# A change to a kernel

A Trainium2 kernel in raw Bass. Each change is traced through the code before it is run; then its result is given, and at the end why.

## The inputs

From the reference program:

~~~python
D_MODEL = 1024
BATCH = 1
SEQ = 128
DEPTH = 1
DEC_BATCH = 1
DEC_SEQ = 128
PAST_LEN = 128
GRID_W = 64
D_S5 = 768
S5_H = 16
N_S5_GROUPS = D_S5 // S5_H
S5_STATE = 64
D_FNET = D_MODEL - D_S5
N_FNET_GROUPS = 4
FNET_GW = D_FNET // N_FNET_GROUPS
N_EXPERTS = 32
TOP_K = 4
D_FF = D_MODEL
SWIGLU_LIMIT = 7.0
SWIGLU_ALPHA = 1.702
RMS_EPS = 1e-6
DT_MIN = 1e-3
DT_MAX = 1e-1
POS_TEMP = 10000.0
kernel_name = 'hymba_s5_fnet_moe_diffusion_step'
_drawn_inputs = setup_inputs
def setup_inputs(seed: int = 0) -> dict:
    key = jax.random.key(seed)
    ks = jax.random.split(key, 32)
    f32 = jnp.float32
    def nrm(k, shape, scale):
        return scale * jax.random.normal(k, shape, f32)
    G, P, H, E, D = N_S5_GROUPS, S5_STATE, S5_H, N_EXPERTS, D_MODEL
    lam_im = jnp.broadcast_to(jnp.pi * jnp.arange(P, dtype=f32), (DEPTH, 2, G, P)) + nrm(ks[7], (DEPTH, 2, G, P), 0.01)
    return {
        'x_prompt': nrm(ks[0], (BATCH, SEQ, D), 1.0),
        'x_sample': nrm(ks[1], (DEC_BATCH, DEC_SEQ, D), 1.0),
        'c': nrm(ks[2], (DEC_BATCH, D), 1.0),
        'state_s5_re': nrm(ks[3], (DEC_BATCH, DEPTH, 2, G, P), 0.3),
        'state_s5_im': nrm(ks[4], (DEC_BATCH, DEPTH, 2, G, P), 0.3),
        'c_ctx': nrm(ks[5], (D,), 1.0),
        'w_ada': nrm(ks[6], (DEPTH, D, 6 * D), D ** -0.5),
        'b_ada': nrm(ks[8], (DEPTH, 6 * D), 0.01),
        'norm1_g': 1.0 + nrm(ks[9], (DEPTH, D), 0.02),
        'w_in': nrm(ks[10], (DEPTH, D, D), D ** -0.5),
        's5_lam_re': -0.5 + nrm(ks[11], (DEPTH, 2, G, P), 0.01),
        's5_lam_im': lam_im,
        's5_log_dt': jax.random.uniform(ks[12], (DEPTH, 2, G), f32, math.log(DT_MIN), math.log(DT_MAX)),
        's5_b_re': nrm(ks[13], (DEPTH, 2, G, P, H), (2 * H) ** -0.5),
        's5_b_im': nrm(ks[14], (DEPTH, 2, G, P, H), (2 * H) ** -0.5),
        's5_c_re': nrm(ks[15], (DEPTH, 2, G, H, P), (2 * P) ** -0.5),
        's5_c_im': nrm(ks[16], (DEPTH, 2, G, H, P), (2 * P) ** -0.5),
        's5_d': nrm(ks[17], (DEPTH, D_S5), 1.0),
        's5_w_glu': nrm(ks[18], (DEPTH, D_S5, D_S5), D_S5 ** -0.5),
        'w_fnet': nrm(ks[19], (DEPTH, N_FNET_GROUPS, FNET_GW, FNET_GW), FNET_GW ** -0.5),
        'w_out': nrm(ks[20], (DEPTH, D, D), D ** -0.5),
        'norm2_g': 1.0 + nrm(ks[21], (DEPTH, D), 0.02),
        'w_router': nrm(ks[22], (DEPTH, D, E), D ** -0.5),
        'b_router': nrm(ks[23], (DEPTH, E), 0.01),
        'w_gate': nrm(ks[24], (DEPTH, E, D, D_FF), D ** -0.5),
        'b_gate': nrm(ks[25], (DEPTH, E, D_FF), 0.01),
        'w_up': nrm(ks[26], (DEPTH, E, D, D_FF), D ** -0.5),
        'b_up': nrm(ks[27], (DEPTH, E, D_FF), 0.01),
        'w_down': nrm(ks[28], (DEPTH, E, D_FF, D), D_FF ** -0.5),
        'b_down': nrm(ks[29], (DEPTH, E, D), 0.01),
        'norm_f_g': 1.0 + nrm(ks[30], (D,), 0.02),
    }
def setup_inputs(seed=0):
    import zlib
    import numpy as np
    out = dict(_drawn_inputs(seed))
    spreads = {}
    factors = {'s5_lam_re': 3.835,
     'b_router': 3.139,
     'b_gate': 8.0,
     'b_up': 8.0,
     'b_down': 8.0,
     'norm_f_g': 2.764}
    for name, (base, spread) in spreads.items():
        noise = np.random.default_rng([zlib.crc32(name.encode()), seed]).standard_normal(out[name].shape)
        drawn = base * np.exp(spread * noise) if base else spread * noise
        out[name] = __import__('jax').numpy.asarray(drawn.astype(out[name].dtype))
    for name, factor in factors.items():
        out[name] = (out[name] * factor).astype(out[name].dtype)
    return out
~~~

## The kernel

This version passes the check below. Parts that the changes do not touch are left out, as marked.

~~~python
import math
from contextlib import ExitStack
import numpy as np
import concourse.bass as bass
from concourse import mybir
F32 = mybir.dt.float32
BF16 = mybir.dt.bfloat16
I32 = mybir.dt.int32
ALU = mybir.AluOpType
ACT = mybir.ActivationFunctionType
AX = mybir.AxisListType
P = 128
D = 1024
L = 128
KD = D // P
CH = 4
NC = L // CH
G = 48
NP = G // 2
HS = 16
ST = 64
DS5 = G * HS
NCT = DS5 // P
TC = 2 * NC
# ... lines 25 to 28 left out
HALF = 512
QU = D // 4
MODW = 256
# ... lines 32 to 37 left out
NSLOT = 12
SCRATCH = 1024
_C = {}
# ... lines 41 to 46 left out
def constant_tile(w_fnet):
# ... lines 48 to 52 left out
    ssel = np.zeros((P, P))
# ... lines 54 to 92 left out
def laid_out(x):
# ... lines 94 to 111 left out
    down = x['w_down'].reshape(1, NE, 4, P, 2, D).transpose(0, 1, 3, 2, 4, 5).reshape(1, NE, D, D)
    return [("constants", constant_tile(x['w_fnet'])), ("positions", position_table()),
            ("tokens", token_rows(x['x_prompt'][0], x['x_sample'][0])), ("params", params), ("b", bt), ("c", ct),
            ("rows", rows), ("skip", skip.reshape(2, HS, NP * HS)), ("w_ada", w_ada), ("w_in5", by_partition(x['w_in'][0][:, :DS5], KD)),
            ("w_inf", by_partition(x['w_in'][0][:, DS5:], KD)),
            ("w_glu", by_partition(w_glu, NCT)), ("w_out", by_partition(w_out, KD)),
            ("biases", np.tile(biases, (3, 1))), ("w_router", by_partition(x['w_router'][0], KD)),
            ("b_router", x['b_router']), ("w_gate", x['w_gate']), ("w_up", x['w_up']), ("w_down", down),
            ("norm_f_g", np.tile(x['norm_f_g'], (P, 1)))]
def build(nc, cst_d, pos_d, x_d, params_d, b_d, c_d, rows_d, skip_d, w_ada, w_in5, w_inf, w_glu, w_out, biases, w_router,
          b_router, w_gate, w_up, w_down, norm_f_g, y_prompt, y_sample, new_re, new_im):
    ctx = ExitStack()
    with ctx:
        BASE = 128 + SCRATCH
        SLOT = 4 * D * 4
        RING = BASE
        A_OFF = RING + 3 * SLOT
        B_OFF = A_OFF + 25344
        C_OFF = B_OFF + 24576
        W_OFF = C_OFF + 24576
        D_OFF = W_OFF + 18432
        U_OFF = D_OFF + 30720
        X_OFF = RING + 11 * SLOT
        HT_OFF = X_OFF + 8192
        F_OFF = RING + NSLOT * SLOT
        def at(name, off, shape, dt=F32):
            n = int(np.prod(shape[1:])) * (2 if dt == BF16 else 4)
            assert off + n <= 229344, name
            return nc.alloc_sbuf_tensor_at(name, shape, dt, offset=off)
        ring = [at(f"ring{i}", RING + i * SLOT, [P, 4, D]) for i in range(NSLOT)]
# ... lines 142 to 147 stand in the diff
        pos = at("pos", B_OFF + 12288, [P, 2, D])
        h_tok = at("h_tok", B_OFF + 12288, [P, 2, D])
        uc = at("uc", B_OFF + 12288, [64, G, CH, HS])
        KK = at("KK", B_OFF, [P, 5, NP, HS])
        ufT = at("ufT", B_OFF + 7680, [P, 2, 2, L])
        Zs = at("Zs", B_OFF + 9728, [P, 2, 2, 256])
        braw = at("braw", B_OFF, [96, 3, D])
# ... lines 155 to 159 left out
        w5 = at("w5", RING, [P, KD, DS5])
        wfn = at("wfn", RING + KD * DS5 * 4, [P, KD, D - DS5])
        rb = at("rb", RING, [P, 3, D])
        h_mid = at("h_mid", RING + 12288, [P, D])
        bb = at("bb", W_OFF, [P, 2, G, 3, HS])
        wglu = at("wglu", W_OFF, [P, NCT, DS5])
        ca = at("ca", D_OFF, [P, 2, 5, G, HS])
        wout = at("wout", RING + SLOT, [P, KD, D])
        U = at("U", U_OFF, [P, NP, TC])
        scan_p = at("scan_p", U_OFF + 6144, [P, 2, 2 * G])
        x_tok = at("x_tok", X_OFF, [P, 2, D])
        sc = at("sc", HT_OFF, [P, 16, G])
        Ap = at("Ap", HT_OFF + 3072, [P, 2, 5, G])
        P4 = at("P4", HT_OFF + 4992, [P, 2, CH, G])
        hT = at("hT", HT_OFF, [P, KD, 256])
        ycT = at("ycT", HT_OFF, [P, KD, 256])
        PT = at("PT", F_OFF, [P, 256])
        Fj = at("Fj", F_OFF + 1024, [P, 2, CH, G])
        Aj = at("Aj", F_OFF + 2560, [P, 2, CH, G])
# ... lines 179 to 184 stand in the diff
        CO = F_OFF + 8192 + 6144
        cst = at("cst", CO, [P, CW])
        CB = CO + _C["triu"][0] * 4
        otmp = at("otmp", CO + _C["ccbd"][0] * 4, [P, HALF])
        selT = at("selT", CB, [P, 2 * P])
        Xs = at("Xs", CB + 1024, [P, QU])
# ... lines 191 to 194 left out
        MD = CO + CW * 4
        mod = at("mod", MD, [P, 6 * MODW])
# ... lines 197 to 202 left out
        modT2 = at("modT2", CB + 1536, [P, 2, KD, 2])
# ... lines 204 to 206 left out
        wrs = at("wrs", MD, [P, KD, 2, NE])
        GA = MD + 6 * MODW * 4
        fso = at("fso", GA + 1856, [G, 2, P])
        gains = at("gains", GA, [P, 2, MODW])
# ... lines 211 to 227 left out
        wrt = at("wrt", GA + 3584 + 224, [P, KD, NE])
# ... lines 229 to 232 left out
        gfs = at("gfs", RING + HOME[0][0][0] * SLOT, [P, D])
        yo = at("yo", RING + SLOT, [P, 2, D])
        sq_end = at("sq_end", RING + SLOT + 8192, [P, 4, HALF])
        def C(name, rows=slice(None)):
            a, b = _C[name]
            return cst[rows, a:b]
        ps = ctx.enter_context(nc.psum_tensor("ps", [P, 8, HALF], F32))
        mods_dram = nc.dram_tensor("mod_rows_kept", [2, 3, D], F32, kind="Internal").ap()
        S = {}
        def sem(name):
            if name not in S:
                S[name] = ctx.enter_context(nc.semaphore(name))
# ... lines 245 to 252 stand in the diff
        for n_, k_ in STAGES:
            first[n_] = len(bank_of)
            for i_ in range(k_ if isinstance(k_, int) else len(k_)):
                b_ = len(bank_of) % NB if isinstance(k_, int) else k_[i_]
                bank_of.append(b_)
                turn_of.append(uses[b_])
                uses[b_] += 1
        bank_full = sem("bank_full")
        bank_drained = [sem(f"bank_drained{b}") for b in range(8)]
        def bank(stage, i=0):
            return ps[:, bank_of[first[stage] + i], :]
        def claim(pe, stage, i=0):
            n = first[stage] + i
            if turn_of[n]:
                pe.wait_ge(bank_drained[bank_of[n]], turn_of[n])
            return bank(stage, i)
        def filled(eng, stage, i=0):
            eng.wait_ge(bank_full, first[stage] + i + 1)
            return bank(stage, i)
        def drained(ins, stage, i=0):
            ins.then_inc(bank_drained[bank_of[first[stage] + i]], 1)
        def emptied(eng, stage, i=0):
            n = first[stage] + i
            eng.wait_ge(bank_drained[bank_of[n]], turn_of[n] + 1)
        OUT = [[ps[:, dq, tau * QU:(tau + 1) * QU] for dq in range(4)] for tau in range(2)]
        def out_half(h):
# ... lines 279 to 296 stand in the diff
        def mod_bank(j):
            b, col = ((5, 0), (7, 0), (6, 0), (6, 1), (7, 0), (5, 0))[j]
            return ps[:, b, col * MODW:(col + 1) * MODW]
        block = ctx.enter_context(nc.Block())
        def tok_rows(j, s):
            b = (j % 2) * 64 + s * 32
            return slice(b, b + 32), j // 2
# ... lines 304 to 316 left out
        def tile_of(turn, m, k):
            a, b = HOME[turn][m]
            return (ring[a] if k < 4 else ring[b])[:, k % 4] if apart(turn, m) else pairs[a][:, k]
        def whole(w):
            return w.rearrange("(p k) c -> p (k c)", k=KD)
# ... lines 322 to 330 left out
        def _(sp):
            def load(dst, src, s):
                sp.dma_start(dst, src).then_inc(sem(s), 16)
            def early(unit):
                h, turn = early_home[unit], early_turn[unit]
                if turn:
                    sp.wait_ge(early_used[h], turn)
                sp.dma_start(early_tile(unit)[:, :, :].rearrange("p k c -> p (k c)"), w_ada[unit[0], unit[1]])\
                    .then_inc(early_in[h], 16)
            load(PT[:, :], params_d, "params_in")
            load(cst[:, :], cst_d, "cst_in")
            load(x_tok[:, :, :].rearrange("p t d -> p (t d)"), x_d, "x_in")
            sp.wait_ge(sem("cleared"), 1)
            for j in range(2):
                load(pos[64 * j + 32:64 * j + 64, :, :].rearrange("p t d -> p (t d)"), pos_d[j], "pos_in")
            early((1, 0))
            early((1, 1))
            load(Bt[:, :, :, :].rearrange("p r g h -> p (r g h)"), b_d, "b_in")
            sp.wait_ge(sem("cleared"), 4)
# ... lines 350 to 360 stand in the diff
                load(skip[r0:r0 + 16, :, :].rearrange("p k h -> p (k h)"), skip_d[g2], "skip_in")
            load(wrt[:, :, :].rearrange("p k e -> p (k e)"), w_router, "route_in")
            sp.wait_ge(early_used[SPARE], 1)
# ... lines 364 to 370 stand in the diff
            for unit in ((4, 1), (5, 0), (5, 1)):
                early(unit)
            sp.wait_ge(sem("KK_ready"), 4)
            for jj in range(CH):
                lags(sp, 1, jj, 0, jj, 1, 5 - jj, "T_in")
# ... lines 376 to 379 left out
            load(wglu[:, :, :].rearrange("p k c -> p (k c)"), w_glu, "wglu_in")
            sp.wait_ge(bank_full, first["yf"] + 1)
            load(brt[:, :], b_router, "route_in")
            sp.wait_ge(sem("T_in"), 16 * N_T)
            sp.wait_ge(sem("T_half_in"), 16 * N_T)
            load(braw[:, :, :].rearrange("p n d -> p (n d)"), biases, "braw_in")
            for i in (1, 2):
                sp.wait_ge(early_used[i], seen[i])
            load(wout[:, :, :].rearrange("p k c -> p (k c)"), w_out, "wout_in")
# ... lines 389 to 393 left out
            def load_half(w, turn, b):
                sp.dma_start(ring[HOME[turn][2][b]][:, :, :].rearrange("p k c -> p (k c)"), half(w, b))\
# ... lines 396 to 401 left out
            sp.wait_ge(early_used[0], seen[0])
# ... lines 403 to 406 left out
            sp.wait_ge(bank_full, first["y"] + 3)
            prefetch(0, 0)
            sp.wait_ge(sem("bias_ready"), 1)
            sp.wait_ge(bank_full, first["zT"] + 3)
# ... lines 411 to 414 left out
            sp.wait_ge(bank_full, first["o3"] + 1)
# ... lines 416 to 419 left out
            sp.wait_ge(bank_full, first["lg1"] + 1)
# ... lines 421 to 456 left out
            for k in range(4):
                sp.dma_start(ring[HOME[1][2][1]][:, k, :],
# ... lines 459 to 464 left out
        def loc_out(copy, b, i, d):
            kb, r, g2 = i // 4, i // 2 % 2, i % 2
            at0, rows = g2 * G + 16 * kb, slice(64 * d, 64 * d + 64)
            chunks = b[rows].rearrange("p (c x) -> p c x", x=16)
            return copy(SL[rows, 1:NC + 1, r, at0:at0 + 16], chunks[:, ::-1, :] if d else chunks)
        def uc_out(copy, b, tau, n, jj):
            return copy(uc[:, 24 * n:24 * n + 24, 2 * tau + jj, :],
                        b[64 * jj:64 * jj + 64, 0:384].rearrange("p (g h) -> p g h", h=HS))
        def zt_out(copy, b, kb):
            return copy(zT[:, 2 * kb:2 * kb + 2, :].rearrange("p g (j x) -> p j g x", j=CH),
                        b.rearrange("p (j g x) -> p j g x", j=CH, g=2))
        def one_stream(a, s):
            return a.rearrange("p (a s c) -> p a s c", s=2, c=NC)[:, :, s, :]
        def state_rows(copy, t, d):
            rows = slice(64 * d, 64 * d + 64)
            chunks = slice(NC - 1 - t, NC - 5 - t if t < NC - 4 else None, -1) if d else slice(t, t + 4)
            return copy(SC[rows, :, :, :, :].rearrange("p r g k (s c) -> p (r g k s) c", c=NC)[:, :, chunks],
                        SL[rows, t:t + 4, :, :].rearrange("p t r x -> p (r x) t"))
        @block.gpsimd
        def _(pool):
            pool.memset(pos[:, :, :], 0.0).then_inc(sem("cleared"), 1)
# ... lines 486 to 493 stand in the diff
            for g2 in range(2):
                r0 = 64 * g2 + 32
                pool.tensor_tensor(KK[r0:r0 + 16, 0, :, :], KK[r0:r0 + 16, 0, :, :], skip[r0:r0 + 16, :, :], ALU.add)\
                    .then_inc(sem("skip_added"), 1)
            for jj in range(CH):
# ... lines 499 to 504 left out
            pool.tensor_tensor(mod[:, 4 * MODW:5 * MODW], mod[:, 4 * MODW:5 * MODW], gains[:, 1, :], ALU.mult)\
                .then_inc(sem("gs2_ready"), 1)
            pool.wait_ge(sem("mT_ready"), 1)
            for s in range(2):
                pool.tensor_tensor(wrs[:, :, s, :], wrt[:, :, :], modT2[:, 1, :, s].unsqueeze(2).broadcast_to([P, KD, NE]),
                                   ALU.mult).then_inc(sem("wrs_ready"), 1)
            pool.wait_ge(sem("rb_in"), 16 * 4)
            for tau in range(2):
                if tau:
                    pool.wait_ge(sem("h2_ready"), 2)
                    for b_ in range(2):
                        h = slice(b_ * HALF, (b_ + 1) * HALF)
# ... lines 517 to 521 left out
                for b_ in range(2):
                    pool.wait_ge(sem("hr_ready"), 2 if tau == 0 else 3 + b_)
                    h = slice(b_ * HALF, (b_ + 1) * HALF)
                    natural = lambda a: a.rearrange("p (r kk k) -> p r kk k", kk=4, k=2)
                    by_k = h2[:, tau, :].rearrange("p (kk r k) -> p r kk k", kk=4, k=2)[:, 64 * b_:64 * b_ + 64]
                    pool.tensor_tensor(by_k, natural(h_mid[:, h]), natural(rb[:, 1, h]), ALU.add)\
# ... lines 528 to 532 left out
        def _(pe):
            ident = C("ident")
# ... lines 535 to 537 left out
            def full(ins):
                ins.then_inc(bank_full, 1)
            def mod_half(j, b_):
                out = mod_bank(j)
                w = early_wait(pe, (j, b_))
                for k in range(4):
# ... lines 544 to 555 stand in the diff
                for q in range(4):
                    ins = pe.matmul(out[32 * q:32 * q + 32, :], ident[:, 32 * q:32 * q + 32], mod[:, j * MODW:(j + 1) * MODW],
                                    start=False, stop=True, skip_group_check=True)
                ins.then_inc(sem("mod_filled"), 1)
            def gt_bank(r, stage, i, at):
                b = claim(pe, stage, i)
                for n in range(4):
                    k = 4 * at + n
                    ins = tr(b[:, n * P:(n + 1) * P], gm[:, r, 2 * k:2 * k + 2, :, :].rearrange("p g j h -> p (g j h)"))
                full(ins)
            def turn_rows(b, j):
                for k in range(2):
                    c0 = j * MODW + k * P
                    ins = tr(b[:, k * P:(k + 1) * P], mod[:, c0:c0 + P])
                return ins
            pe.wait_ge(sem("cst_in"), 16)
            b = claim(pe, "m12")
            for t in range(2):
                wf = C("wfbd")[:, t * P:(t + 1) * P]
                pe.matmul(b[:, t * 256:t * 256 + P], C("ccbd"), wf, start=True, stop=True)
                ins = pe.matmul(b[:, t * 256 + P:(t + 1) * 256], C("nscbd"), wf, start=True, stop=True)
            full(ins)
            pe.wait_ge(sem("cs_ready"), 1)
            mod_half(1, 0)
            mod_half(1, 1)
            pe.wait_ge(sem("h_ready"), 2)
            for i in range(4):
                b = claim(pe, "hT", i)
                for k in range(2):
                    for tau in range(2):
# ... lines 586 to 619 stand in the diff
                b = claim(pe, "U", i)
                for n in range(8):
# ... lines 622 to 627 stand in the diff
            for kb in range(3):
                for r in range(2):
                    banks = [claim(pe, "loc", 4 * kb + 2 * r + g2) for g2 in range(2)]
                    for n in range(8):
                        k = 8 * kb + n
                        for g2 in range(2):
                            rows = slice(64 * g2, 64 * g2 + 64)
                            o = banks[g2].rearrange("p (c n s) -> p n s c", n=8, s=2)
                            ins = pe.matmul(o[:, n], GT[rows, r, k, :], U[rows, k, :].rearrange("p (s c) -> p s c", c=NC),
                                            start=True, stop=True)
                            if n == 7:
                                full(ins)
            mod_half(2, 1)
            mod_half(3, 0)
            pe.wait_ge(sem("wfn_in"), 16)
            b = claim(pe, "uf")
            for t in range(2):
                for k in range(KD):
                    ins = pe.matmul(b[:, t * 256:(t + 1) * 256], wfn[:, k, t * P:(t + 1) * P], hT[:, k, :],
                                    start=(k == 0), stop=(k == KD - 1))
            full(ins)
            mod_half(3, 1)
# ... lines 650 to 652 left out
            m12 = cst[:, _C["ccbd"][0]:_C["ccbd"][0] + 512]
            for s in range(2):
                b = claim(pe, "Z", s)
# ... lines 656 to 710 left out
            turn_rows(ps[:, 7, 256:512], 4).then_inc(sem("mT_full"), 1)
# ... lines 712 to 721 left out
            pe.matmul(ps[0:2, 6, 0:NE], C("ones", slice(0, 1))[:, 0:2], brt[:, :], start=False, stop=True,
                      skip_group_check=True).then_inc(sem("lgr_full"), 1)
# ... lines 724 to 798 left out
            def gather(r):
                pe.wait_ge(sem("sel_ready"), r + 1)
                for tau in range(2):
                    for dq in range(4):
                        ins = pe.matmul(pX[32 * dq:32 * dq + 32, :], sel[:, tau, :],
                                        h2[:, tau, dq * QU:(dq + 1) * QU], start=(tau == 0), stop=(tau == 1),
                                        skip_group_check=True)
# ... lines 806 to 836 left out
            def expert_round(R, pair, turn, last=False, bound=None):
# ... lines 838 to 873 left out
                for k in range(KD):
# ... lines 875 to 878 left out
                    for dq in range(4):
                        ins = pe.matmul(pY[32 * dq:32 * dq + 32, :], actT[:, k % 2, (k // 2) * 32:(k // 2) * 32 + 32],
                                        tile_of(turn, 2, k)[:, dq * QU:(dq + 1) * QU], start=False, stop=(k == KD - 1),
                                        skip_group_check=True)
                    if k % 4 == 3:
                        ins.then_inc(unit_used[2 + k // 4], 1)
            for bb_ in range(8):
                if uses[bb_]:
                    pe.wait_ge(bank_drained[bb_], uses[bb_])
# ... lines 888 to 906 left out
        def _(act):
            def copy_signal(dst, src, stage, i, s):
                drained(act.copy(dst, src), stage, i)
                emptied(act, stage, i)
                act.sem_inc(sem(s), 1)
# ... lines 912 to 918 left out
            act.wait_ge(sem("pos_added"), 1)
            for tau in range(2):
                act.activation(h_tok[:, tau, :], x_tok[:, tau, :], ACT.Square, scale=D ** -0.5, accum_out=ss[:, tau:tau + 1])\
                    .then_inc(sem("ss_ready"), 1)
            act.wait_ge(sem("ss_ready"), 2)
            act.activation(ss[:, 4:6], ss[:, 0:2], ACT.Sqrt, bias=EPS).then_inc(sem("rms_ready"), 1)
            act.wait_ge(sem("powers"), 1)
            act.copy(P4[0:64, :, :, :], Ap[0:64, :, 3::-1, :]).then_inc(sem("P4_ready"), 1)
            act.copy(P4[64:128, :, :, :], Ap[64:128, :, 0:4, :]).then_inc(sem("P4_ready"), 1)
            act.wait_ge(sem("rs_ready"), 1)
            for tau in range(2):
                act.mul(h_tok[:, tau, :], x_tok[:, tau, :], ss[:, 6 + tau:7 + tau]).then_inc(sem("h_ready"), 1)
            copy_signal(cst[:, _C["ccbd"][0]:_C["ccbd"][0] + 512], filled(act, "m12"), "m12", 0, "m12_ready")
            act.copy(Aj[0:64, :, :, :], Ap[0:64, :, 1:5, :]).then_inc(sem("tables_laid"), 1)
            act.copy(Aj[64:128, :, :, :], Ap[64:128, :, 4:0:-1, :]).then_inc(sem("tables_laid"), 1)
            def per_stream(a):
                return a.rearrange("p (k g) -> p g k", g=2).unsqueeze(3).broadcast_to([P, 2, NP, 2])
            def a4(x, r):
                return a4c[:, x, r, :].rearrange("p (g k s) -> p g k s", g=2, s=2)
            act.copy(a4(0, 0), per_stream(Ap[:, 0, 4, :])).then_inc(sem("tables_laid"), 1)
# ... lines 939 to 984 stand in the diff
                copy_signal(U[:, 8 * i:8 * i + 8, :], b.rearrange("p (k x) -> p k x", x=TC), "U", i, "U_ready")
            for i in range(12):
                loc_out(act.copy, filled(act, "loc", i), i, 0).then_inc(sem("loc_ready_act"), 1)
            def mod_sum(j):
                act.wait_ge(sem("mod_filled"), max(j, 3) + 1)
                act.activation(mod[:, j * MODW:(j + 1) * MODW], mod_bank(j), ACT.Identity, bias=1.0 if j == 4 else 0.0)\
                    .then_inc(sem("mod_sums"), 1)
            act.wait_ge(sem("ca_ready"), 1)
            b = filled(act, "uf")
            for t in range(2):
                ins = act.copy(ufT[:, t, :, :].rearrange("p s (j c) -> p s j c", c=NC),
                               b[:, t * 256:(t + 1) * 256].rearrange("p (j s c) -> p s j c", s=2, c=NC))
            drained(ins, "uf")
            emptied(act, "uf")
            act.sem_inc(sem("ufT_ready"), 1)
            def lay_states(t, halves=(0, 1)):
                act.wait_ge(sem("state"), t + 3)
                for d in halves:
                    state_rows(act.copy, t, d).then_inc(sem("states_laid"), 1)
            lay_states(0)
            for s in range(2):
                b = filled(act, "Z", s)
                copy_signal(Zs[:, s, :, :], b.rearrange("p (t x) -> p t x", x=256), "Z", s, "Zs_ready")
            for i in range(4):
                b = filled(act, "K", i)
                copy_signal(KK[:, :, 6 * i:6 * i + 6, :].rearrange("p m k h -> p k m h"),
                            b[:, 0:480].rearrange("p (k m h) -> p k m h", m=5, h=HS), "K", i, "KK_ready")
# ... lines 1012 to 1024 left out
            for kb in range(3):
                b = filled(act, "y", kb)
                drained(act.activation(Zg[:, kb, :, :].rearrange("p j (k h) -> p k j h", h=HS),
# ... lines 1028 to 1039 left out
            for kb in range(3):
                b = filled(act, "zT", kb)
                drained(zt_out(act.copy, b, kb), "zT", kb)
                emptied(act, "zT", kb)
                act.sem_inc(sem("zT_ready"), 1)
            act.copy(lgr[:, NE:NE + 2], C("eye", slice(0, 2))[:, 0:2]).then_inc(sem("lgr_ready"), 1)
            act.wait_ge(sem("lgr_full"), 1)
            act.copy(lgr[:, 0:NE], ps[0:2, 6, 0:NE]).then_inc(sem("lgr_ready"), 1)
            for i in range(3):
                if i == 2:
                    act.wait_ge(sem("lgc_full"), 1)
                    act.copy(lgc[:, :], ps[:, 6, 256:256 + NE + 2]).then_inc(sem("lgc_ready"), 1)
                b = filled(act, "glu", i)
                drained(act.activation(ycT[:, 2 * i:2 * i + 2, :], b.rearrange("p (t x) -> p t x", x=256), ACT.Sigmoid),
# ... lines 1054 to 1058 left out
            act.copy(gate2[0][:, :], b[:, 0:QU]).then_inc(sem("gate2_ready"), 1)
            drained(act.copy(gate2[1][:, :], b[:, QU:2 * QU]), "g2")
# ... lines 1061 to 1069 left out
            def norm2(tau):
# ... lines 1071 to 1074 left out
                act.activation(ss[:, 4 + tau:5 + tau], ss[:, tau:tau + 1], ACT.Sqrt, bias=EPS).then_inc(sem("rms_ready"), 1)
            def scale_row(tau):
                act.wait_ge(sem("rs_ready"), tau + 2)
                for b_ in range(2):
                    h = slice(b_ * HALF, (b_ + 1) * HALF)
                    act.wait_ge(sem("hg_ready"), 1 if tau == 0 else 2 + b_)
                    act.mul(h_mid[:, h], h_mid[:, h], ss[:, 6 + tau:7 + tau]).then_inc(sem("hr_ready"), 1)
# ... lines 1082 to 1089 left out
            for dq in range(4):
                act.wait_ge(bank_drained[dq], uses[dq])
# ... lines 1092 to 1095 left out
            def empty_x(r):
                act.wait_ge(sem("gathered"), r + 1)
                act.copy(Xs[:, :], pX).then_inc(sem("Xs_ready"), 1)
            empty_x(0)
            act.wait_ge(sem("X_turned"), 1)
            act.copy(XT[:, :, :], pT.rearrange("p (n x) -> p n x", x=P)).then_inc(sem("XT_ready"), 1)
            act.wait_ge(sem("tables"), 1)
            total = act.value_load(tbl[0:1, 2 * NRT + NE:2 * NRT + NE + 1], min_val=NE, max_val=NR)
            with act.Fori(0, total) as R:
                act.wait_ge(sem("gcl_ready"), R + 1)
                act.activation(sgm[:, :], gcl[:, :], ACT.Sigmoid, scale=1.702).then_inc(sem("sgm_ready"), 1)
# ... lines 1107 to 1113 left out
            for tau in range(2):
                for h in range(2):
                    if h or tau:
                        act.wait_ge(sem("xg_ready"), 2 * tau + h)
                    act.activation(sq_end[:, 2 * tau + h, :].rearrange("p (q c) -> p q c", q=2), out_half(h)[:, :, tau, :], ACT.Square,
                                   scale=D ** -0.5, accum_out=rsm[:, tau, h:h + 1]).then_inc(sem("ss_ready"), 1)
                act.wait_ge(sem("ms_ready"), tau + 1)
                act.activation(ss[:, 4 + tau:5 + tau], ss[:, tau:tau + 1], ACT.Sqrt, bias=EPS).then_inc(sem("rms_ready"), 1)
# ... lines 1122 to 1127 left out
        def _(dve):
            n_ = [0]
            def link(ins):
                n_[0] += 1
                ins.then_inc(sem("dve_chain"), 1)
                dve.wait_ge(sem("dve_chain"), n_[0])
# ... lines 1134 to 1154 left out
            dve.wait_ge(sem("cleared"), 2)
# ... lines 1156 to 1169 left out
            def cmul(ore, oim, ar, ai, br, bi, t):
# ... lines 1171 to 1175 left out
                tt(oim, oim, t, ALU.add)
            dve.wait_ge(sem("x_in"), 16)
            dve.wait_ge(sem("pos_in"), 32)
            tt(x_tok[:, :, :], x_tok[:, :, :], pos[:, :, :], ALU.add)
            dve.sem_inc(sem("pos_added"), 1)
# ... lines 1181 to 1184 left out
            link(dve.tensor_scalar(v(12), A(0, 1), -1.0, None, ALU.add))
# ... lines 1186 to 1190 left out
            tt(v(13), v(13), v(5), ALU.add)
            tt(v(13), v(13), v(10), ALU.mult)
            tt(v(14), A(1, 1), v(0), ALU.mult)
            tt(v(5), v(12), li, ALU.mult)
            tt(v(14), v(14), v(5), ALU.subtract)
            tt(v(14), v(14), v(10), ALU.mult)
# ... lines 1197 to 1234 stand in the diff
            dve.sem_inc(sem("gm_ready"), 1)
            dve.wait_ge(sem("c_in"), 32)
            dve.wait_ge(sem("tables_laid"), 6)
            four = [P, CH, G, HS]
            ar, ai = (Aj[:, r, :, :].unsqueeze(3).broadcast_to(four) for r in range(2))
            cr, ci = (ca[:, r, 0, :, :].unsqueeze(1).broadcast_to(four) for r in range(2))
# ... lines 1241 to 1256 left out
            for i in range(12):
                link(loc_out(dve.tensor_copy, filled(dve, "loc", i), i, 1))
                dve.wait_ge(sem("loc_ready_act"), i + 1)
                dve.sem_inc(bank_drained[bank_of[first["loc"] + i]], 1)
            def both(step):
                return SL[:, step, :, :]
            for step in range(NC):
# ... lines 1264 to 1266 left out
                dve.tensor_tensor(both(step + 1), both(step + 1), scan_p[:, :, :], ALU.add).then_inc(sem("state"), 1)
# ... lines 1268 to 1284 left out
            def residual(tau, dh, stage, i=0):
# ... lines 1286 to 1288 left out
                dve.sem_inc(bank_drained[bank_of[first[stage] + i]], 1)
# ... lines 1290 to 1296 left out
            def logits(tau):
# ... lines 1298 to 1302 left out
                dve.sem_inc(bank_drained[bank_of[first[f"lg{tau}"]]], 1)
# ... lines 1304 to 1321 left out
            dve.sem_inc(bank_drained[bank_of[first["xT2"]]], 1)
# ... lines 1323 to 1340 left out
            dve.sem_inc(bank_drained[bank_of[first["rk"]]], 1)
# ... lines 1342 to 1347 left out
            dve.sem_inc(bank_drained[bank_of[first["cu"]]], 1)
# ... lines 1349 to 1360 left out
            dve.sem_inc(bank_drained[bank_of[first["tb"]]], 1)
# ... lines 1362 to 1382 left out
            with dve.Fori(0, total) as R:
# ... lines 1384 to 1408 left out
                dve.scalar_tensor_tensor(out=g2x[:, :], in0=gate2[1][:, :], scalar=slot_s[:, 1:2], in1=g2x[:, :],
                                         op0=ALU.mult, op1=ALU.add).then_inc(sem("g2x_ready"), 1)
# ... lines 1411 to 1415 left out
            def with_gain(tau, h):
                cols = slice(h * HALF, (h + 1) * HALF)
                dve.tensor_tensor(yo[:, tau, cols].rearrange("p (q c) -> p q c", q=2), out_half(h)[:, :, tau, :],
                                  gfs[:, cols].rearrange("p (q c) -> p q c", q=2), ALU.mult).then_inc(sem("xg_ready"), 1)
# ... lines 1420 to 1454 left out
~~~

## The check

Each version is built for the chip and then run in the instruction-level simulator with its race detector on. The run must end, and the outputs must be finite and agree with the reference within bounds. A version can fail by a data race, a semaphore race, a deadlock, NaN or inf, wrong values, a read of memory that it has not written, or a refusal by the build. The simulator fills memory that was never written with NaN and refuses most reads of bytes that still belong to an earlier tile.

## Change 1, to the kernel above

~~~diff
--- before.py
+++ after.py
@@ -142,6 +142,7 @@
         HOME = (((9, 10), (5, 6), (3, 4)), ((7, 8), (1, 2), (11, 0)))
         pairs = {a: at(f"pair{a}", RING + a * SLOT, [P, KD, D]) for a in (1, 3, 5, 7, 9)}
         spare = at("spare", D_OFF, [P, 4, D])
+        spare_w = at("spare_w", W_OFF, [P, 4, D])
         gm = at("gm", A_OFF, [P, 2, G, CH, HS])
         SL = at("SL", A_OFF, [P, NC + 1, 2, 2 * G])
         prod = at("prod", B_OFF, [P, G, CH, HS])
@@ -179,6 +180,8 @@
         a4c = at("a4c", F_OFF + 4096, [P, 2, 2, 2 * G])
         scan_w = at("scan_w", F_OFF + 5632, [P, 2, 2, 2 * G])
         modT1 = at("modT1", F_OFF, [P, 2, KD, 2])
+        shift_cols = at("shift_cols", F_OFF + 64, [P, 48])
+        shift_u = at("shift_u", U_OFF, [P, 384])
         h2 = at("h2", F_OFF, [P, 2, D])
         Bt = at("Bt", F_OFF + 8192, [P, 2, G, HS])
         bias3 = at("bias3", F_OFF + 8192, [96, 3, D], BF16)
@@ -245,8 +248,9 @@
             return S[name]
         N_T = 10
         NB = 5
-        STAGES = (("m12", 1), ("hT", 4), ("gt0", (6, 0)), ("m1T", (7,)), ("u0", (0, 1)), ("gt0b", (2, 3, 4, 5)), ("gt1", 6),
-                  ("u1", 2), ("U", 3), ("loc", 12), ("uf", 1), ("Z", 2), ("K", 4), ("yf", 1), ("y", 3), ("fin", 1),
+        STAGES = (("m12", (0,)), ("hT", (1, 2, 3, 4)), ("m1T", (7,)), ("gt0a", (2, 3)), ("m1Tb", (7,)), ("gt0b", (4, 6)), ("su", (5,)),
+                  ("gt0c", (2, 3)), ("u0", (0, 1)), ("u1a", (4,)), ("gt1", (2, 3, 6, 2, 3, 6)), ("u1b", (5,)), ("U", 3),
+                  ("loc", 12), ("uf", 1), ("Z", 2), ("K", 4), ("yf", 1), ("y", 3), ("fin", 1),
                   ("zT", 3), ("glu", (2, 3, 4)), ("g2", (7,)), ("o", (0, 1, 2)), ("xT0", (5, 6)), ("lg0", (4,)), ("xT1", (5,)),
                   ("o3", (3,)), ("xT2", (6,)), ("lg1", (7,)), ("rk", (5,)), ("cu", (7,)), ("tb", (4,)))
         first, bank_of, turn_of, uses = {}, [], [], [0] * 8
@@ -279,18 +283,18 @@
             return ps[:, 2 * h:2 * h + 2, :].rearrange("p q (t c) -> p q t c", t=2)
         pG, pU, pX, pY = (ps[:, b, 0:QU] for b in (4, 5, 6, 7))
         pA, pS, pT = (ps[:, b, QU:2 * QU] for b in (4, 5, 6))
-        SPARE = 3
-        EARLY = (((1, 0), 0), ((1, 1), 1), ((0, 0), 2), ((0, 1), SPARE), ((2, 0), 2), ((2, 1), 0), ((3, 0), 2), ((3, 1), 0),
+        SPARE, SPARE_W = 3, 4
+        EARLY = (((1, 0), 2), ((1, 1), SPARE), ((0, 0), SPARE_W), ((0, 1), 2), ((2, 0), 2), ((2, 1), 0), ((3, 0), 2), ((3, 1), 0),
                  ((4, 0), 2), ((4, 1), 1), ((5, 0), 0), ((5, 1), 2))
-        early_home, early_turn, seen = {}, {}, [0] * 4
+        early_home, early_turn, seen = {}, {}, [0] * 5
         for u_, h_ in EARLY:
             early_home[u_], early_turn[u_] = h_, seen[h_]
             seen[h_] += 1
-        early_in = [sem(f"early_in{i}") for i in range(4)]
-        early_used = [sem(f"early_used{i}") for i in range(4)]
+        early_in = [sem(f"early_in{i}") for i in range(5)]
+        early_used = [sem(f"early_used{i}") for i in range(5)]
         def early_tile(unit):
             h = early_home[unit]
-            return spare if h == SPARE else ring[h]
+            return spare if h == SPARE else spare_w if h == SPARE_W else ring[h]
         def early_wait(eng, unit):
             eng.wait_ge(early_in[early_home[unit]], 16 * (early_turn[unit] + 1))
             return early_tile(unit)
@@ -350,11 +354,10 @@
             for s in range(2):
                 load(mod[s:P:32, :], rows_d[:, 0:6 * MODW], "rows_in")
                 load(gains[s:P:32, :, :].rearrange("q n i -> q (n i)"), rows_d[:, 6 * MODW:8 * MODW], "rows_in")
+            for h in range(2):
+                load(w5[:, 4 * h:4 * h + 4, :].rearrange("p k c -> p (k c)"), w_in5[:, 4 * h * DS5:4 * (h + 1) * DS5], f"w5_in{h}")
             early((0, 0))
             early((0, 1))
-            for h in range(2):
-                sp.wait_ge(early_used[h], 1)
-                load(w5[:, 4 * h:4 * h + 4, :].rearrange("p k c -> p (k c)"), w_in5[:, 4 * h * DS5:4 * (h + 1) * DS5], f"w5_in{h}")
             load(wfn[:, :, :].rearrange("p k c -> p (k c)"), w_inf, "wfn_in")
             for g2 in range(2):
                 r0 = 64 * g2 + 32
@@ -364,7 +367,7 @@
             for r in range(2):
                 load(ca[:, r, 0, :, :].rearrange("p g h -> p (g h)"), c_d[:, r * G * HS:(r + 1) * G * HS], "c_in")
             early((2, 0))
-            sp.wait_ge(bank_full, first["u1"] + 2)
+            sp.wait_ge(bank_full, first["u1b"] + 1)
             for unit in ((2, 1), (3, 0), (3, 1), (4, 0)):
                 early(unit)
             sp.wait_ge(bank_full, first["uf"] + 1)
@@ -486,8 +489,7 @@
             pool.memset(cs[:, :], 0.0).then_inc(sem("cleared"), 1)
             pool.memset(mod[:, :], 0.0).then_inc(sem("cleared"), 1)
             pool.memset(gains[:, :, :], 0.0).then_inc(sem("cleared"), 1)
-            pool.wait_ge(sem("pos_added"), 1)
-            pool.wait_ge(sem("Fj_ready"), 1)
+            pool.wait_ge(early_used[SPARE_W], 1)
             pool.memset(bb[:, :, :, :, :], 0.0).then_inc(sem("cleared"), 1)
             pool.wait_ge(sem("skip_in"), 32)
             pool.wait_ge(sem("KK_ready"), 4)
@@ -544,12 +546,12 @@
                     kk = 4 * b_ + k
                     for q in range(4):
                         ins = pe.matmul(out[32 * q:32 * q + 32, :], cs[:, 2 * kk:2 * kk + 32],
-                                        w[:, k, q * MODW:(q + 1) * MODW], start=(kk == 0), stop=(kk == 7 and j < 2),
+                                        w[:, k, q * MODW:(q + 1) * MODW], start=(kk == 0), stop=(kk == 7 and j == 1),
                                         skip_group_check=True)
                 ins.then_inc(early_used[early_home[j, b_]], 1)
                 if b_ == 0:
                     return
-                if j < 2:
+                if j == 1:
                     pe.wait_ge(early_used[early_home[j, b_]], early_turn[j, b_] + 1)
                     pe.sem_inc(sem("mod_filled"), 1)
                     return
@@ -586,34 +588,51 @@
                         ins = tr(b[:, k * 256 + tau * P:k * 256 + (tau + 1) * P],
                                  h_tok[:, tau, (2 * i + k) * P:(2 * i + k + 1) * P])
                 full(ins)
+            pe.wait_ge(sem("mod_rows"), 1)
+            b = claim(pe, "m1T")
+            full(turn_rows(b[:, 0:256], 1))
+            def project(n, tau, b, ready):
+                for k in range(KD):
+                    if tau == 0:
+                        if n == 0 and k % 4 == 0:
+                            pe.wait_ge(sem(f"w5_in{k // 4}"), 16)
+                        pe.wait_ge(sem(ready), 2 * k + 2)
+                    ins = pe.matmul(b[:, 0:384], hT[:, k, tau * P:(tau + 1) * P], w5[:, k, n * 384:(n + 1) * 384],
+                                    start=(k == 0), stop=(n == 1 and k == KD - 1), skip_group_check=True)
+                return ins
+            u0 = [claim(pe, "u0", tau) for tau in range(2)]
+            project(0, 0, u0[0], "hT_scaled")
             mod_half(0, 0)
+            project(0, 1, u0[1], "hT_scaled")
+            pe.wait_ge(sem("rows_in"), 16 * 4)
             mod_half(0, 1)
             pe.wait_ge(sem("gm_ready"), 1)
             for i in range(2):
-                gt_bank(0, "gt0", i, i)
-            pe.wait_ge(sem("mod_rows"), 2)
-            b = claim(pe, "m1T")
-            turn_rows(b[:, 0:256], 1)
-            full(turn_rows(b[:, 256:512], 0))
-            def project(n):
-                for tau in range(2):
-                    b = claim(pe, f"u{n}", tau)
-                    for k in range(KD):
-                        if n == 0 and tau == 0:
-                            if k % 4 == 0:
-                                pe.wait_ge(sem(f"w5_in{k // 4}"), 16)
-                            pe.wait_ge((sem("hT_act"), sem("hT_dve"))[k // 2 % 2], 2 * (k % 2 + 1) + 4 * (k // 4))
-                        ins = pe.matmul(b[:, 0:384], hT[:, k, tau * P:(tau + 1) * P], w5[:, k, n * 384:(n + 1) * 384],
-                                        start=(k == 0), stop=(k == KD - 1))
-                    full(ins)
-            project(0)
-            for i in range(4):
+                gt_bank(0, "gt0a", i, i)
+            pe.wait_ge(sem("shift_row"), 1)
+            b = claim(pe, "m1Tb")
+            full(turn_rows(b[:, 0:256], 0))
+            for i in range(2):
                 gt_bank(0, "gt0b", i, 2 + i)
+            b = claim(pe, "su")
+            pe.wait_ge(sem("shift_turned"), 1)
+            for kk in range(2):
+                for q in range(4):
+                    k = 2 * q + kk
+                    ins = pe.matmul(b[32 * q:32 * q + 32, 0:384], shift_cols[:, 2 * k:2 * k + 32], w5[:, k, 0:384],
+                                    start=(kk == 0), stop=(kk == 1), skip_group_check=True)
+            full(ins)
+            for i in range(2):
+                gt_bank(0, "gt0c", i, 4 + i)
+            pe.wait_ge(sem("shift_u_ready"), 1)
+            for tau in range(2):
+                full(pe.matmul(u0[tau][:, 0:384], C("ssel"), shift_u[:, :], start=False, stop=True, skip_group_check=True))
+            full(project(1, 0, claim(pe, "u1a"), "hT_shifted"))
             pe.wait_ge(sem("gm_ready"), 2)
             for i in range(6):
                 gt_bank(1, "gt1", i, i)
-            project(1)
-            pe.wait_ge(bank_drained[6], 1)
+            full(project(1, 1, claim(pe, "u1b"), "hT_shifted"))
+            emptied(pe, "gt1", 5)
             mod_half(2, 0)
             pe.wait_ge(sem("uc_ready"), 8)
             for i in range(3):
@@ -622,6 +641,8 @@
                     k = 8 * i + n
                     ins = tr(b[:, n * 64:(n + 1) * 64], uc[:, 2 * k:2 * k + 2, :, :].rearrange("p g j h -> p (g j h)"))
                 full(ins)
+            pe.wait_ge(bank_drained[6], 1)
+            mod_half(2, 0)
             pe.wait_ge(sem("U_ready"), 3)
             pe.wait_ge(sem("GT_ready"), 12)
             pe.wait_ge(sem("bb_ready"), 1)
@@ -939,46 +960,72 @@
             act.copy(a4(0, 1), per_stream(Ap[:, 0, 4, :])).then_inc(sem("tables_laid"), 1)
             act.copy(a4(1, 0), per_stream(Ap[:, 1, 4, :])).then_inc(sem("tables_laid"), 1)
             act.mul(a4(1, 1), per_stream(Ap[:, 1, 4, :]), -1.0).then_inc(sem("tables_laid"), 1)
+            def turned(stage, j):
+                b = filled(act, stage)[:, 0:256].rearrange("p (k q r) -> p k q r", k=2, q=4)
+                drained(act.copy(modT1[:, j, :, :].rearrange("p (q k) s -> p k q s", k=2), b[:, :, :, 0:2]), stage)
+                emptied(act, stage)
+            act.wait_ge(sem("tables_laid"), 6)
+            turned("m1T", 0)
+            for k in range(KD):
+                b = filled(act, "hT", k // 2)[:, (k % 2) * 256:(k % 2 + 1) * 256]
+                for s in range(2):
+                    act.mul(one_stream(hT[:, k, :], s), one_stream(b, s), modT1[:, 0, k, s:s + 1]).then_inc(sem("hT_scaled"), 1)
+                if k % 2 == 1:
+                    act.wait_ge(sem("hT_scaled"), 2 * k + 2)
+                    act.sem_inc(bank_drained[bank_of[first["hT"] + k // 2]], 1)
             def gt_out(r, stage, i, at):
                 b = filled(act, stage, i)
                 drained(act.copy(GT[:, r, 4 * at:4 * at + 4, :], b.rearrange("p (k x) -> p k x", x=P)), stage, i)
                 emptied(act, stage, i)
                 act.sem_inc(sem("GT_ready"), 1)
             act.wait_ge(sem("tables_laid"), 6)
-            for i in range(2):
-                gt_out(0, "gt0", i, i)
-            act.wait_ge(sem("modT1_ready"), 2)
-            for k in (0, 1, 4, 5):
-                b = filled(act, "hT", k // 2)[:, (k % 2) * 256:(k % 2 + 1) * 256]
+            act.wait_ge(sem("cleared"), 5)
+            act.wait_ge(sem("gm_ready"), 1)
+            fwd, bwd = slice(0, 64), slice(64, 128)
+            for x in (0, 2):
+                act.copy(bb[fwd, 0, :, x, :], gm[fwd, 0, :, 3, :]).then_inc(sem("bb_laid"), 1)
+            for x in (1, 2):
+                act.copy(bb[bwd, 0, :, x, :], gm[bwd, 0, :, 0, :]).then_inc(sem("bb_laid"), 1)
+            def shift_columns(k):
                 for s in range(2):
-                    act.activation(one_stream(hT[:, k, :], s), one_stream(b, s), ACT.Identity, scale=modT1[:, 0, k, s:s + 1],
-                                   bias=modT1[:, 1, k, s:s + 1]).then_inc(sem("hT_act"), 1)
-                if k % 2 == 1:
-                    act.wait_ge(sem("hT_act"), 4 * (k // 4 + 1))
-                    act.sem_inc(bank_drained[bank_of[first["hT"] + k // 2]], 1)
-            def uc_halves(n):
-                for tau in range(2):
-                    b = filled(act, f"u{n}", tau)
-                    uc_out(act.copy, b, tau, n, 0).then_inc(sem("uc_ready"), 1)
-                    drained(uc_out(act.copy, b, tau, n, 1), f"u{n}", tau)
-                    emptied(act, f"u{n}", tau)
-                    act.sem_inc(sem("uc_ready"), 1)
-            uc_halves(0)
-            for i in range(4):
-                gt_out(0, "gt0b", i, 2 + i)
+                    x = one_stream(hT[:, k, :], s)
+                    act.activation(x, x, ACT.Identity, bias=modT1[:, 1, k, s:s + 1]).then_inc(sem("hT_shifted"), 1)
+            act.wait_ge(sem("mod_filled"), 2)
+            act.copy(mod[:, 0:MODW], mod_bank(0)).then_inc(sem("shift_row"), 1)
+            gt_out(0, "gt0a", 0, 0)
+            turned("m1Tb", 1)
+            act.sem_inc(sem("shift_turned"), 1)
+            gt_out(0, "gt0a", 1, 1)
+            shift_columns(0)
+            gt_out(0, "gt0b", 0, 2)
+            copy_signal(shift_u[:, :], filled(act, "su")[:, 0:384], "su", 0, "shift_u_ready")
+            gt_out(0, "gt0b", 1, 3)
+            for k in (1, 2):
+                shift_columns(k)
+            gt_out(0, "gt0c", 0, 4)
+            for k in (3, 4):
+                shift_columns(k)
+            gt_out(0, "gt0c", 1, 5)
+            for k in (5, 6, 7):
+                shift_columns(k)
+            def uc_halves(n, tau, stage, i):
+                b = filled(act, stage, i)
+                uc_out(act.copy, b, tau, n, 0).then_inc(sem("uc_ready"), 1)
+                drained(uc_out(act.copy, b, tau, n, 1), stage, i)
+                emptied(act, stage, i)
+                act.sem_inc(sem("uc_ready"), 1)
+            uc_halves(0, 0, "u0", 0)
+            uc_halves(0, 1, "u0", 1)
+            uc_halves(1, 0, "u1a", 0)
             for i in range(6):
                 gt_out(1, "gt1", i, i)
-            act.wait_ge(sem("cleared"), 5)
             act.wait_ge(sem("gm_ready"), 2)
-            fwd, bwd = slice(0, 64), slice(64, 128)
-            act.copy(bb[fwd, :, :, 0, :], gm[fwd, :, :, 3, :]).then_inc(sem("bb_laid"), 1)
-            act.copy(bb[bwd, :, :, 1, :], gm[bwd, :, :, 0, :]).then_inc(sem("bb_laid"), 1)
-            act.copy(bb[fwd, 0, :, 2, :], gm[fwd, 0, :, 3, :]).then_inc(sem("bb_laid"), 1)
-            act.copy(bb[bwd, 0, :, 2, :], gm[bwd, 0, :, 0, :]).then_inc(sem("bb_laid"), 1)
+            act.copy(bb[fwd, 1, :, 0, :], gm[fwd, 1, :, 3, :]).then_inc(sem("bb_laid"), 1)
+            act.copy(bb[bwd, 1, :, 1, :], gm[bwd, 1, :, 0, :]).then_inc(sem("bb_laid"), 1)
             act.mul(bb[fwd, 1, :, 2, :], gm[fwd, 1, :, 3, :], -1.0).then_inc(sem("bb_laid"), 1)
             act.mul(bb[bwd, 1, :, 2, :], gm[bwd, 1, :, 0, :], -1.0).then_inc(sem("bb_laid"), 1)
-            uc_halves(1)
-            act.wait_ge(sem("bb_laid"), 6)
+            uc_halves(1, 1, "u1b", 0)
+            act.wait_ge(sem("bb_laid"), 8)
             act.sem_inc(sem("bb_ready"), 1)
             for i in range(3):
                 b = filled(act, "U", i)
@@ -1197,38 +1244,22 @@
             dve.wait_ge(sem("P4_ready"), 2)
             bc = lambda a: a.unsqueeze(1).broadcast_to([P, CH, G])
             cmul(Fj[:, 0], Fj[:, 1], bc(v(13)), bc(v(14)), P4[:, 0], P4[:, 1], sc[:, 5:9, :])
-            dve.sem_inc(sem("Fj_ready"), 1)
             dve.wait_ge(sem("b_in"), 16)
             wr, wi = (Fj[:, r, :, :].rearrange("p j g -> p g j").unsqueeze(3).broadcast_to([P, G, CH, HS]) for r in range(2))
             br, bi = (Bt[:, r, :, :].unsqueeze(2).broadcast_to([P, G, CH, HS]) for r in range(2))
             def mod_rows(j, gain=None):
-                dve.wait_ge(sem("mod_filled"), (2, 1)[j])
+                dve.wait_ge(sem("mod_filled"), 1)
                 m = mod[:, j * MODW:(j + 1) * MODW]
                 tt(m, mod_bank(j), m, ALU.add)
                 if gain is not None:
                     link(dve.scalar_tensor_tensor(out=m, in0=m, scalar=1.0, in1=gains[:, gain, :], op0=ALU.add, op1=ALU.mult))
                 dve.sem_inc(sem("mod_rows"), 1)
+            dve.wait_ge(sem("rows_in"), 16 * 4)
+            mod_rows(1, 0)
             tt(gm[:, 0], wr, br, ALU.mult)
             tt(prod[:, :, :, :], wi, bi, ALU.mult)
-            dve.wait_ge(sem("rows_in"), 16 * 4)
-            mod_rows(1, 0)
             tt(gm[:, 0], gm[:, 0], prod[:, :, :, :], ALU.subtract)
             dve.sem_inc(sem("gm_ready"), 1)
-            mod_rows(0)
-            m1T = filled(dve, "m1T").rearrange("p (j k q r) -> p j k q r", j=2, k=2, q=4)
-            for j in range(2):
-                link(dve.tensor_copy(modT1[:, j, :, :].rearrange("p (q k) s -> p k q s", k=2), m1T[:, j, :, :, 0:2]))
-                dve.sem_inc(sem("modT1_ready"), 1)
-            dve.sem_inc(bank_drained[bank_of[first["m1T"]]], 1)
-            dve.wait_ge(sem("tables_laid"), 6)
-            for k in (2, 3, 6, 7):
-                b = filled(dve, "hT", k // 2)[:, (k % 2) * 256:(k % 2 + 1) * 256]
-                for s in range(2):
-                    dve.tensor_scalar(one_stream(hT[:, k, :], s), one_stream(b, s), modT1[:, 0, k, s:s + 1],
-                                      modT1[:, 1, k, s:s + 1], ALU.mult, ALU.add).then_inc(sem("hT_dve"), 1)
-                if k % 2 == 1:
-                    dve.wait_ge(sem("hT_dve"), 4 * (k // 4 + 1))
-                    dve.sem_inc(bank_drained[bank_of[first["hT"] + k // 2]], 1)
             tt(gm[:, 1], wr, bi, ALU.mult)
             tt(prod[:, :, :, :], wi, br, ALU.mult)
             tt(gm[:, 1], gm[:, 1], prod[:, :, :, :], ALU.add)
~~~

### Trace

1. The diff in order.
   - `spare_w` at `W_OFF`, 16384 B.
   - `shift_cols` at `F_OFF + 64` and `shift_u` at `U_OFF`.
   - `STAGES`: new bank lists, with stages `m1Tb`, `gt0a`, `gt0c`, `su`, `u1a`, `u1b`.
   - `EARLY`: new homes, with a fifth pair of `early_in`/`early_used` semaphores.
   - SP: the `w5` loads move ahead of `early((0, 0))` and lose their waits; the later gate becomes `first["u1b"] + 1`.
   - Pool: the memset of `bb` waits on `early_used[SPARE_W]`.
   - PE: `mod_half(0, ·)` adds rows through `ident`; `project` is split around the scale and the shift; `mod_half(2, 0)` stays after `gt1`, and a second one is added after the U transposes.
   - ACT: scales and shifts `hT`, fills `shift_u`, and lays `bb` in eight parts.
   - DVE: loses `mod_rows(0)`, the `modT1` copies and its share of `hT`.

2. Space and ring overlap. Does `w5` without its waits collide with an early unit? `w5` spans 8*768*4 = 24576 B from `RING`, and `wfn` ends at 32768, so together they fill ring 0 and ring 1. Units (1,0) and (0,1) now use ring 2, which starts at 32768; (1,1) uses `spare`; (0,0) uses `spare_w`. The first unit in ring 0 is (2,1), behind the `u1b` gate; the first in ring 1 is (4,1), behind `uf`. The overlap is excluded.

3. `spare_w` against `bb`. Both begin at `W_OFF`. Pool clears `bb` after `early_used[4]` reaches 1, which `mod_half(0, 0)` gives on its last matmul. ACT writes `bb` after `cleared` reaches 5. That chain is ordered. PE does not wait on Pool's memset of `bb` before that point, so no cycle forms.

4. Is bank 5 shared safely by `mod_bank(0)` and `su`? `mod_half(0, 1)` increments `mod_filled` to 2, ACT copies the bank to `mod` and increments `shift_row`, and PE waits on `shift_row` before it claims `su`. The ident matmul reads `mod[:, 0:256]` before ACT overwrites it, and `mod_filled` orders the two. PE waited `rows_in` at 64 first. Closed.

5. Bank 7: `mod_half(1, ·)` fills columns 0:256, DVE reads them and increments `mod_rows`, and PE waits for it before the transposes of `m1T`. `m1Tb` has turn 1, so its claim waits for the first drain.

6. Open accumulation in banks 0 and 1. `project(0, ·)` starts with `start=True`, and the later `ssel` matmul uses `start=False`. The Trainium skill's PSUM page says another start in the same bank and quadrant would clear the bits. Between them `gt0a`, `gt0b`, `gt0c` use banks 2, 3, 4, 6, `su` uses 5, and `m1Tb` uses 7. Nothing clears banks 0 or 1.

7. `shift_cols` has 48 columns from `F_OFF + 64`. Columns 0..15 are exactly `modT1[:, 1]`, at bytes 64..127. For k = 7 the slice is 14:46, whose tail lies in `PT`, loaded from `params_d`. Those tail columns land in rows other than 32q and 32q+1. The values are finite and written. The full contents of `ssel` are left out; nothing printed makes it choose them.

8. `hT` in place. `shift_columns(0)` runs after `turned("m1Tb", 1)`, whose fill follows both `project(0, ·)` passes on PE. The PSUM page states that matmuls start and complete in program order. The last `hT_scaled` wait is 16 at k = 7. `project(1, 0)` waits `hT_shifted` at 2k+2, that is 2, 8 at k = 3, and 16. The order holds.

9. Ring 2 counts. Home 2 holds (1,0) turn 0, (0,1) turn 1, (2,0) turn 2, (3,0) turn 3, (4,0) turn 4, (5,1) turn 5. `early(unit)` waits `early_used[2] >= turn`. `mod_half` ends its four slices with `ins.then_inc(early_used[early_home[j, b_]], 1)`. After (1,0), (0,1) and the first (2,0), `early_used[2]` is 1, 2, 3.

10. Does the added `mod_half(2, 0)` replace the earlier one? The first call is a context line right after `emptied(pe, "gt1", 5)`, and the added call follows the U loop. Both run. With b_ = 0 the function returns after the matmuls, so each one reads ring 2 and raises `early_used[2]`: to 3, then to 4.

11. SP meanwhile: the gate `first["u1b"] + 1` is met once `project(1, 1)` is full, before the first `mod_half(2, 0)`. `early((2, 1))` has turn 0 on ring 0 and does not wait. `early((3, 0))` waits for `early_used[2] >= 3`, met by the first call, and starts a 2 MiB DMA into ring 2. The second call waits only for `early_in[2] >= 48`, already true from (2,0), then reads `w[:, k, ...]` in ring 2. PE's intervening waits are `uc_ready` 8, the claims of U and `bank_drained[6]` at 1; none of them holds SP back, and none waits for the DMA. Could any line order that DMA after the second read? SP has only the count 3. The write of (3,0) and the read are unordered.

12. Further consequence: `early((4, 0))` waits for 4, which the second (2,0) supplies before `mod_half(3, 0)` reads its tile. That is a second overwrite of a tile still to be read. The second call also starts the bank 6 group again, so `mod` columns of unit 2 could be formed from unit (3,0) weights.

13. Automatic banks: the 24 earlier entries put U on 4, 0, 1 and loc from bank 2. `claim` follows `turn_of`, so these shift consistently where printed.

14. Weighing: the forecast is a race on ring 2 between SP's load of unit (3,0) and PE's repeated read for (2,0), with no edge on any schedule. Wrong values would follow from the same cause, but the race detector should meet the unordered pair first. The early_used increments all come from one engine in order, so a semaphore race is the less likely label.

Verdict before the run: it fails with a data race (chance of passing: 4 in 100).

### Result

The version read memory that it had not written, or went out of bounds.

~~~text
RuntimeError: Attempt to read data for sbuf tensor shift_cols_105 (id: 62) accessed memory that's potentially conflicting with
  - PT_99 (line 140, 
~~~

## Trying a fix

The message names a read of `shift_cols` that meets bytes of `PT`; the list after `PT_99 (line 140,` is cut. `shift_cols` has 48 columns from `F_OFF + 64`, bytes 64 to 255, and no line writes through that name. ACT writes `modT1[:, 1]`, bytes 64 to 127 only; bytes 128 to 255 still belong to `PT`, which spans 1024. The first `su` slice, `0:32`, already spans bytes 64 to 191. Step 7 took this tail as harmless because it is finite. The line declaring `shift_cols` set it off. A repair must write every column that the slices read through their own tile. Beside `shift_u` there is room below the later `U`, without writing over more of `PT`. Steps 10 to 12 found the repeated `mod_half(2, 0)`, which must go too.

~~~diff
--- before.py
+++ after.py
@@ -181,5 +181,5 @@
         scan_w = at("scan_w", F_OFF + 5632, [P, 2, 2, 2 * G])
         modT1 = at("modT1", F_OFF, [P, 2, KD, 2])
-        shift_cols = at("shift_cols", F_OFF + 64, [P, 48])
+        shift_cols = at("shift_cols", U_OFF + 1536, [P, 48])
         shift_u = at("shift_u", U_OFF, [P, 384])
         h2 = at("h2", F_OFF, [P, 2, D])
@@ -490,4 +490,5 @@
             pool.memset(mod[:, :], 0.0).then_inc(sem("cleared"), 1)
             pool.memset(gains[:, :, :], 0.0).then_inc(sem("cleared"), 1)
+            pool.memset(shift_cols[:, :], 0.0).then_inc(sem("shift_cleared"), 1)
             pool.wait_ge(early_used[SPARE_W], 1)
             pool.memset(bb[:, :, :, :, :], 0.0).then_inc(sem("cleared"), 1)
@@ -642,6 +643,4 @@
                     ins = tr(b[:, n * 64:(n + 1) * 64], uc[:, 2 * k:2 * k + 2, :, :].rearrange("p g j h -> p (g j h)"))
                 full(ins)
-            pe.wait_ge(bank_drained[6], 1)
-            mod_half(2, 0)
             pe.wait_ge(sem("U_ready"), 3)
             pe.wait_ge(sem("GT_ready"), 12)
@@ -961,10 +960,10 @@
             act.copy(a4(1, 0), per_stream(Ap[:, 1, 4, :])).then_inc(sem("tables_laid"), 1)
             act.mul(a4(1, 1), per_stream(Ap[:, 1, 4, :]), -1.0).then_inc(sem("tables_laid"), 1)
-            def turned(stage, j):
+            def turned(stage, dst):
                 b = filled(act, stage)[:, 0:256].rearrange("p (k q r) -> p k q r", k=2, q=4)
-                drained(act.copy(modT1[:, j, :, :].rearrange("p (q k) s -> p k q s", k=2), b[:, :, :, 0:2]), stage)
+                drained(act.copy(dst, b[:, :, :, 0:2]), stage)
                 emptied(act, stage)
             act.wait_ge(sem("tables_laid"), 6)
-            turned("m1T", 0)
+            turned("m1T", modT1[:, 0, :, :].rearrange("p (q k) s -> p k q s", k=2))
             for k in range(KD):
                 b = filled(act, "hT", k // 2)[:, (k % 2) * 256:(k % 2 + 1) * 256]
@@ -990,9 +989,10 @@
                 for s in range(2):
                     x = one_stream(hT[:, k, :], s)
-                    act.activation(x, x, ACT.Identity, bias=modT1[:, 1, k, s:s + 1]).then_inc(sem("hT_shifted"), 1)
+                    act.activation(x, x, ACT.Identity, bias=shift_cols[:, 2 * k + s:2 * k + s + 1]).then_inc(sem("hT_shifted"), 1)
             act.wait_ge(sem("mod_filled"), 2)
             act.copy(mod[:, 0:MODW], mod_bank(0)).then_inc(sem("shift_row"), 1)
             gt_out(0, "gt0a", 0, 0)
-            turned("m1Tb", 1)
+            act.wait_ge(sem("shift_cleared"), 1)
+            turned("m1Tb", shift_cols[:, 0:16].rearrange("p (q k s) -> p k q s", k=2, s=2))
             act.sem_inc(sem("shift_turned"), 1)
             gt_out(0, "gt0a", 1, 1)
~~~

Pool clears all 48 columns, ACT fills the first 16 after `shift_cleared`, and PE reads after `shift_turned`, so every byte belongs to `shift_cols`. It ends at `U_OFF + 1728`; `U` is written only after `hT_shifted` reached 16. One `mod_half(2, 0)` leaves `early_used[2]` at 3 until unit (3,0) is used. The risks are a left-out tile at that offset, the added semaphore, and `ssel` contents or another hidden fault; they look moderate. Chance of passing: 82 in 100.

The patched version passed the check.

The run confirms that clearing and filling `shift_cols` under its own name, with one `mod_half(2, 0)`, passes; the patched version was not run on a chip. The patch removes both the refused read and the repeated call. It keeps the call before the U transposes, so the later place that the change added is given up. No run tested removing the second call alone, or the move to `U_OFF + 1536` alone. Clearing and filling at `F_OFF + 64`, ordered after the last use of the `PT` bytes that `shift_cols` covers, was another place to mend.

## Why change 1 failed

The rule that decides the case is the check's: most reads are refused where their bytes still belong to an earlier tile, whether or not their values are finite. Before the change the shifts were read here through `modT1`, in single columns, each written first through that name.

The second fault is the repeated `mod_half(2, 0)`. A wait for at least a count is met by the first use of a tile that reaches it, so `early((3, 0))` counts the first call and leaves the second read of ring 2 unordered. No run reached a verdict on that race.

On a chip columns 0 to 15 would hold the intended shifts. The stale `PT` values reach only `su` rows other than 32q and 32q + 1. Harm depends on whether `ssel` ignores those rows; its full contents are not printed. For that fault, likely only the checker objects (not run).

The trace in hindsight. Step 7 stood at the fault and closed it. It says the tail "lies in `PT`, loaded from `params_d`" and that "The values are finite and written". That asks only whether some tensor once wrote the bytes, not whether `shift_cols` did. It also looks at k = 7 alone, though the slice at k = 0 already leaves the 16 written columns. The stated rule of the check, and the absence of any write to `shift_cols` in the diff, would have shown it.

Steps 10 to 12 hold on the printed code: both `mod_half(2, 0)` calls run, and the load of (3, 0) into ring 2 is unordered with the second read. The patched version has only the first call, after `emptied(pe, "gt1", 5)`. The failing run stopped before it could report that race, because `su` comes earlier on PE. Step 14 ranked it first only because step 7 had been closed.

To carry over. When a change adds a new name over bytes of older tensors, list the writes made under that name and compare them with the widest slice read, the padding columns included. For most reads, finite bytes from an older owner do not satisfy this checker.
